# A change to a kernel

A Trainium2 kernel in raw Bass. Each change is traced through the code before it is run; then its result is given, and at the end why.

## The inputs

From the reference program:

~~~python
D_MODEL = 1024
BATCH = 1
SEQ = 256
DEPTH = 2
MIX_WIDTH = D_MODEL
GM_HEADS = 4
GM_WIDTH = MIX_WIDTH // 2
GM_HEAD_DIM = GM_WIDTH // GM_HEADS
GM_CHUNK = 128
GLA_HEADS = 4
GLA_WIDTH = MIX_WIDTH - GM_WIDTH
GLA_DV = GLA_WIDTH // GLA_HEADS
GLA_KEY_WIDTH = GLA_WIDTH // 2
GLA_DK = GLA_KEY_WIDTH // GLA_HEADS
GLA_GATE_RANK = 16
GLA_TAU = 16.0
GLA_CHUNK = 64
IN_COLS = 2 * GM_WIDTH + 2 * GLA_KEY_WIDTH + 2 * GLA_WIDTH + GLA_GATE_RANK
D_FF = 2816
N_EXPERTS = 8
TOP_K = 2
D_FF_EXPERT = 3584
N_DENSE = (DEPTH + 1) // 2
N_MOE = DEPTH // 2
LN_EPS = 1e-5
RMS_EPS = 1e-6
DEEPNORM_ALPHA = (2 * DEPTH) ** 0.25
DEEPNORM_BETA = (8 * DEPTH) ** -0.25
GRID_W = 64
HEAD_DIM = 64
A_HEADS = 8
A_KV_HEADS = 2
B_HEADS = 8
B_KV_HEADS = 2
C_HEADS = D_MODEL // HEAD_DIM
Q_BLOCK = 128
WINDOW = 128
NA_KH = 8
NA_KW = 16
MEM_TOKENS = 256
MEM_HEADS = 4
MEM_HEAD_DIM = D_MODEL // MEM_HEADS
D_FF_2 = 256 * ((8 * D_MODEL // 3 + 255) // 256)
ROPE_THETA = 10000.0
N_ODD = DEPTH // 2
def setup_inputs(seed=0):
    out = dict(first_inputs(seed))
    for name, value in second_inputs(seed + 1).items():
        if name != "x":
            out[name + "_2"] = value
    return out
def setup_inputs(seed=0):
    import zlib
    import numpy as np
    out = dict(_drawn_inputs(seed))
    spreads = {}
    factors = {'gm_ln_b': 8.0,
     'gla_ba': 4.957,
     'ab_q_gain_2': 8.0,
     'ab_k_gain_2': 8.0,
     'ab_sink_2': 8.0,
     'c_rpb_2': 8.0}
    for name, (base, spread) in spreads.items():
        noise = np.random.default_rng([zlib.crc32(name.encode()), seed]).standard_normal(out[name].shape)
        drawn = base * np.exp(spread * noise) if base else spread * noise
        out[name] = __import__('jax').numpy.asarray(drawn.astype(out[name].dtype))
    for name, factor in factors.items():
        out[name] = (out[name] * factor).astype(out[name].dtype)
    return out
~~~

## The kernel

This version passes the check below. Parts that the changes do not touch are left out, as marked.

~~~python
import numpy as np
import concourse.bass as bass
from concourse import mybir
P = 128
F32 = mybir.dt.float32
F32R = mybir.dt.float32r
ALU = mybir.AluOpType
ACT = mybir.ActivationFunctionType
AX = mybir.AxisListType
T = 256
TT = T // P
D = 1024
# ... lines 13 to 22 left out
D_FF, D_FFE, N_EXP = 2816, 3584, 8
FC = 256
HD = 64
# ... lines 26 to 37 left out
NQ = D_FFE // FE
RING = 9
MIX_RING = 6
SLOT = 2048
NFF = D_FF // FC
AHEAD = 4
# ... lines 44 to 46 left out
def build_constants():
    cols = []
# ... lines 49 to 73 left out
    return np.concatenate(cols, axis=1)
CONST_ARRAY = build_constants()
class Steps:
    def __init__(self, nc, name, counted, by=1):
# ... lines 78 to 81 left out
        self.by = by
    def step(self, *keys):
        self.value += self.by
        for key in keys:
            assert key not in self.made, key
            self.made[key] = self.value
        return self.sem, self.by
    def same(self, key, made):
        self.made[key] = self.made[made]
    def at(self, *key):
        if self.known:
            return self.sem, self.known[key]
        return self.sem, 1
# ... lines 95 to 98 left out
    def wait_ge(self, sem, value):
        if self.passed.get(sem, 0) < value:
            self.passed[sem] = value
            self.eng.wait_ge(sem, value)
class Program:
    def __init__(self, nc, a, out, counted):
# ... lines 105 to 109 left out
        self.t = self.steps("tensor_results")
        self.rounded = self.steps("weights_rounded")
        self.s = self.steps("scalar_results")
        self.split = self.steps("weights_split")
        self.v = self.steps("vector_results")
        self.g = self.steps("gpsimd_results")
        self.landed = self.landings("landed")
        self.x_landed = [self.steps(f"x_landed{tt}", 16) for tt in range(TT)]
# ... lines 118 to 123 stand in the diff
        self.stored = self.steps("stores", 16)
        self.place_memory()
        self.plan_slots()
    def steps(self, name, by=1):
        self.all_steps[name] = made = Steps(self.nc, name, self.counted, by)
        return made
    def landings(self, name):
        return [[self.steps(f"slot{i}{part}_{name}", 16) for part in ("", "h")] for i in range(RING)]
# ... lines 132 to 134 left out
        at = [base]
# ... lines 136 to 143 left out
        self.x_hi = put("x_hi", [P, KT, T], F32R)
        self.x_lo = put("x_lo", [P, KT, T], F32R)
        self.rows = put("x_rows", [P, TT, D])
# ... lines 147 to 150 left out
        self.cols = put("param_cols", [P, P])
# ... lines 152 to 162 left out
        self.sink = put("sink", [P, 8])
        self.minus_sink = put("minus_sink", [P, 8])
        self.zero = put("zero", [P, 1])
        self.gains = put("gains", [P, 2, HD])
# ... lines 167 to 171 left out
        self.raw, self.part_hi, self.part_lo, self.raw_hi = [], [], [], []
# ... lines 173 to 215 left out
        self.gla, _ = overlay([
            ("k_for_chunk", [P, NCH, 2, T], F32, None), ("scoresT", [P, TT, GLA_HEADS, T], F32, None),
            ("u", [P, TT, GM_W], F32, None), ("vg", [P, TT, GM_W], F32, None),
            ("v_gla", [P, TT, GLA_W], F32, None), ("silu_g", [P, TT, GLA_W], F32, None),
            ("q_heads", [P, 2, 2, T], F32, None), ("k_inv", [P, 2, T], F32, None),
            ("log_a", [P, 2, T], F32, None), ("tmp_a", [P, 2, T], F32, None),
# ... lines 222 to 238 left out
        self.ab, _ = overlay([
            ("qT", [P, KT, T], F32, None), ("cat_lo", [P, KT, T], F32R, None), ("kT", [P, 4, T], F32, None),
            ("proj", [P, TT, 1536], F32, None),
            ("p0", [P, TT, T], F32, None), ("p1", [P, TT, T], F32, None), ("p2", [P, TT, T], F32, None),
            ("p3", [P, TT, T], F32, None), ("p4", [P, TT, T], F32, None), ("p5", [P, TT, T], F32, None),
            ("pT0", [P, TT, T], F32, None), ("pT1", [P, TT, T], F32, None),
# ... lines 245 to 250 left out
        self.bank = [nc.alloc_psum_tensor(f"bank{i}", [P, 512], F32) for i in range(8)]
# ... lines 252 to 271 left out
        self.ring = Ring(self, self.landed, self.rounded, self.split)
        self.first_loads = {}
        for st, stage in enumerate(self.stages):
# ... lines 275 to 300 left out
        self.ring.place([st for st, stage in enumerate(self.stages) if stage[0] in ("gla", "ab", "c", "mem")],
                        [st for st, stage in enumerate(self.stages) if stage[0] == "moe"])
    def plan_attention(self, st, blocks, wo, last_head):
        n = 2 * len(blocks)
        self.ring.square_blocks(st, [(w, c, kh) for w, c in blocks for kh in range(2)]
                                + [(wo, c, kh) for kh in range(2) for c in (0, 512)])
# ... lines 307 to 315 left out
class Ring:
    def __init__(self, p, landed, rounded, split):
        self.p, self.landed, self.rounded, self.split = p, landed, rounded, split
        self.names, self.load, self.frees = [], {}, []
        self.slot, self.before = {}, {}
    def add(self, name, load):
        self.names.append(name)
        self.load[name] = load
    def square_blocks(self, st, blocks):
        for n, (w, col, kh) in enumerate(blocks):
            src = w[kh * 512:(kh + 1) * 512, col:col + 512].rearrange("(k p) n -> p k n", p=P)
            self.add((st, n), [("whole", src)])
    def up(self, st, q, w_gate, w_up, col):
        for kh in range(2):
# ... lines 330 to 343 left out
        for k, (q, tt) in enumerate(order):
# ... lines 345 to 349 left out
    def expert_chunks(self, st, times=1):
# ... lines 351 to 357 left out
        last = times * N_EXP * NQ - 1
# ... lines 359 to 371 left out
    def place(self, mixers, halves, slots=range(RING)):
# ... lines 373 to 413 left out
        for what, holder in coming:
            assert holder is not None or what in self.slot
    def where(self, name):
        i = self.slot[name]
        if isinstance(i, tuple):
            i, part = i
            return (self.p.raw, self.p.raw_hi)[part][i], self.landed[i][part]
        return self.p.raw[i], self.landed[i][0]
    def fetch(self, *names):
        p = self.p
        for name in names:
            raw, landed = self.where(name)
            if self.before[name] is not None:
                p.sp.wait_ge(*p.t.at(*self.before[name]))
            wide = raw[:, :].rearrange("p (k m n) -> p k m n", k=2, m=2)
            views = {
                "whole": raw[:, :].rearrange("p (k n) -> p k n", k=4),
                "gate": raw[:, :].rearrange("p (k m n) -> p k m n", k=4, m=2)[:, :, 0, :],
                "up": raw[:, :].rearrange("p (k m n) -> p k m n", k=4, m=2)[:, :, 1, :],
# ... lines 433 to 438 stand in the diff
        return [name for name in names if not isinstance(self.slot[name], tuple)]
    def round(self, *names):
        p = self.p
        for name in self.whole(names):
            i = self.slot[name]
            p.act.wait_ge(*self.landed[i][0].at(name, self.load[name][-1][0]))
            p.nc.scalar.activation(p.part_hi[i][:, :], p.raw[i][:, :], ACT.Copy).then_inc(*self.rounded.step((name,)))
    def subtract(self, *names):
        p = self.p
        for name in self.whole(names):
            i = self.slot[name]
# ... lines 450 to 455 stand in the diff
        self.p.pe.wait_ge(*landed.at(name, "wide_up"))
        return raw[:, :].rearrange("p (k m n) -> p k m n", k=2, m=2)
    def landed_down(self, st, q, d):
        name = (st, "down", q, d)
        raw, landed = self.where(name)
        self.p.pe.wait_ge(*landed.at(name, "rows"))
# ... lines 462 to 467 stand in the diff
    nc.tensor.matmul(out, stat_hi, move_hi, start=start, stop=False, skip_group_check=True)
    nc.tensor.matmul(out, stat_hi, move_lo, start=False, stop=False, skip_group_check=True)
    return nc.tensor.matmul(out, stat_lo, move_hi, start=False, stop=stop, skip_group_check=True)
def pe_turn_block(p, src, bank, *key):
    nc = p.nc
    for k in range(4):
        mm = nc.tensor.transpose(p.bank[bank][:, k * P:(k + 1) * P], src[:, k * P:(k + 1) * P], p.const("identity"))
    mm.then_inc(*p.t.step(key))
def pe_turn_rows(p, st, tt, halves=(0, 1)):
    for half in halves:
        p.pe.wait_ge(*p.v.at("rows", st, tt, half))
        pe_turn_block(p, p.rows[:, tt, half * 512:(half + 1) * 512], 2 * tt + half, "rows_turned", st, 2 * tt + half)
def pe_meanwhile(p, bank, n):
    for _ in range(n):
        p.nc.tensor.matmul(p.bank[bank][:, 0:P], p.const("identity"), p.const("identity"), start=True, stop=True,
                           skip_group_check=True)
def pe_four(p, out, hi, lo, kh, tt, w_hi, w_lo, start, stop):
    for k in range(4):
        kk = kh * 4 + k
        mm = product(p.nc, out, hi[:, kk, tt * P:(tt + 1) * P], lo[:, kk, tt * P:(tt + 1) * P],
# ... lines 488 to 493 stand in the diff
        slot = (st, n + kh)
        w_hi, w_lo = p.ring.ready(slot)
        if x:
            pe.wait_ge(*p.v.at("x", st, 2 * tt + kh))
        mm = pe_four(p, p.bank[bank][:, :], hi, lo, kh, tt, w_hi, w_lo, kh == 0, kh == 1)
        if kh == 0:
            if tt == 1:
                mm.then_inc(*p.t.step(("used", slot)))
            if between is not None:
                between()
    if tt == 1:
        mm.then_inc(*p.t.step((name, st, n, tt), ("used", slot)))
    else:
        mm.then_inc(*p.t.step((name, st, n, tt)))
def pe_transposed(p, st, n, banks, hi, lo, name):
    for kh in range(2):
        slot = (st, n + kh)
        w_hi, w_lo = p.ring.ready(slot)
        for b in range(2):
            for m in (2 * b, 2 * b + 1):
                for k in range(4):
                    kk = kh * 4 + k
# ... lines 516 to 520 left out
        if kh == 0:
            mm.then_inc(*p.t.step(("used", slot)))
        else:
            mm.then_inc(*p.t.step((name, st, n, 1), ("used", slot)))
def pe_transposed_part(p, st, n, b, bank, hi, lo, name, kh, m):
    slot = (st, n + kh)
    w_hi, w_lo = p.ring.ready(slot)
    for k in range(4):
        kk = kh * 4 + k
        w = slice(k * 512 + m * P, k * 512 + (m + 1) * P)
        mm = product(p.nc, p.bank[bank][:, (m % 2) * T:(m % 2 + 1) * T], w_hi[:, w], w_lo[:, w],
                     hi[:, kk, :], lo[:, kk, :], start=(kk == 0 and m % 2 == 0), stop=(kk == KT - 1))
# ... lines 533 to 542 left out
def pe_out_part(p, st, n, tt, half, kh, hi, lo, last):
    slot = (st, n)
    w_hi, w_lo = p.ring.ready(slot)
    mm = pe_four(p, p.bank[2 * tt + half][:, :], hi, lo, kh, tt, w_hi, w_lo, kh == 0, kh == 1)
# ... lines 547 to 553 left out
def pe_out_projection(p, st, n, hi, lo, early=False):
    following = p.stages[st + 1][0]
    for kh in range(2):
        for half in range(2):
            pe_out_part(p, st, n + 2 * kh + half, 0, half, kh, hi, lo, last=early and kh == 0)
    if following == "mem":
        p.pe.wait_ge(*p.small_landed[st + 1].at("mem"))
        for b in range(4):
            pe_turn_block(p, p.mem_row[:, b // 2, b % 2 * 512:(b % 2 + 1) * 512], 4 + b, "mem_turned", st + 1, b)
    for kh in range(1 if early else 0, 2):
        for half in range(2):
            if half == 1 and kh == 1 and following != "mem":
                pe_turn_rows(p, st, 0)
            pe_out_part(p, st, n + 2 * kh + half, 1, half, kh, hi, lo, last=True)
def pe_out_early(p, st, n, head, hi, lo, halves=(0, 1)):
    p.pe.wait_ge(*p.v.at("cat_parts", st, head))
# ... lines 570 to 581 stand in the diff
def pe_ffn_up(p, st, k, q, tt, kh):
    slot = (st, "up", q, kh)
    w_hi, w_lo = p.ring.ready(slot)
    p.pe.wait_ge(*p.v.at("x", st, 2 * tt + kh))
    mm = pe_four(p, p.bank[4 + k % 2][:, :], p.x_hi, p.x_lo, kh, tt, w_hi, w_lo, kh == 0, kh == 1)
# ... lines 587 to 589 left out
    if tt == 1:
        made.append(("used", slot))
# ... lines 592 to 599 left out
        mm = p.nc.tensor.transpose(p.bank[6 + k % 2][:, j * P:(j + 1) * P], p.h[k % 2][:, j * P:(j + 1) * P], p.const("identity"))
    mm.then_inc(*p.t.step(("h_turned", st, k)))
def pe_ffn_down(p, st, k, q, tt):
    slot = (st, "down", q)
    w_hi, w_lo = p.ring.ready(slot)
    p.pe.wait_ge(*p.v.at("hT", st, k))
    for j in range(2):
        for half in range(2):
            cols = slice(j * D + half * 512, j * D + (half + 1) * 512)
# ... lines 609 to 616 left out
def pe_tile_up(p, st, k, q, j, kh):
    slot = (st, "up", q, kh)
    w_hi, w_lo = p.ring.ready(slot)
    for tt in range(TT):
        p.pe.wait_ge(*p.v.at("x", st, 2 * tt + kh))
    for m in range(2):
        for k4 in range(4):
            kk = kh * 4 + k4
# ... lines 625 to 634 left out
def pe_tile_down(p, st, k, q, j):
    slot = (st, "down", q)
    w_hi, w_lo = p.ring.ready(slot)
    p.pe.wait_ge(*p.v.at("hT", st, k))
    for tt in range(TT):
        for half in range(2):
            cols = slice(j * D + half * 512, j * D + (half + 1) * 512)
# ... lines 642 to 647 left out
def pe_ffn(p, st):
    order = ffn_order()
    for k, (q, part) in enumerate(order):
# ... lines 651 to 656 left out
        if k == 1 and st:
            pe_turn_rows(p, st - 1, 1)
# ... lines 659 to 662 left out
    k = len(order) - 1
    pe_ffn_turn(p, st, k)
    if st + 1 < len(p.stages):
        pe_turn_rows(p, st, 0)
# ... lines 667 to 677 stand in the diff
    pe.wait_ge(*p.v.at("a_parts", st))
    for k in range(KT):
        mm = product(nc, p.bank[2][0:GLA_RANK, 0:T], g["a_hi"][:, k, :], g["a_lo"][:, k, :],
                     p.x_hi[:, k, :], p.x_lo[:, k, :], start=(k == 0), stop=(k == KT - 1))
# ... lines 682 to 686 left out
    for dt in range(2):
        mm = nc.tensor.matmul(p.bank[3][:, dt * T:(dt + 1) * T], g["wa2"][:, dt * P:(dt + 1) * P], p.small[0:GLA_RANK, 0:T],
                              start=True, stop=True, skip_group_check=True)
    mm.then_inc(*p.t.step(("z", st)))
    pe_transposed(p, st, 4, [0, 1], p.x_hi, p.x_lo, "qk")
    for tt in range(TT):
        pe.wait_ge(*p.s.at(("u", "vg")[tt], st, 0))
        pe_rows_block(p, st, 6, tt, 4 + tt, p.x_hi, p.x_lo, "v")
# ... lines 695 to 706 left out
        mm = nc.tensor.transpose(p.bank[6][:, h * P:(h + 1) * P], g["ws"][:, h, :], p.const("identity"))
# ... lines 708 to 711 left out
        for tt in range(TT):
# ... lines 713 to 716 left out
    def turn_cat(half, banks):
        for tt in range(TT):
            pe.wait_ge(*p.v.at("cat", st, half, tt))
            src = g["silu_g"] if half else g["u"]
            pe_turn_block(p, src[:, tt, :], banks[tt], "cat_turned", st, half, tt)
    pe.wait_ge(*p.s.at("vg", st, 1))
# ... lines 723 to 725 left out
    for tt in range(TT):
        for h in range(GLA_HEADS):
            for jt in range(tt + 1):
                mm = nc.tensor.matmul(p.bank[2 + tt][:, h * P:(h + 1) * P], g["scoresT"][:, jt, h, tt * P:(tt + 1) * P],
                                      g["v_gla"][:, jt, h * P:(h + 1) * P], start=(jt == 0), stop=(jt == tt),
                                      skip_group_check=True)
# ... lines 732 to 774 left out
def pe_weigh(p, st, heads, pT, item, after):
# ... lines 776 to 780 left out
    for j in range(heads[item[0]]["out"][2]):
        for kt in range(TT):
            for i in item:
                b, rows, parts = heads[i]["out"]
# ... lines 785 to 787 left out
def pe_attention(p, st, heads, items, prob, pT, meanwhile, idle=()):
# ... lines 789 to 804 left out
    for tt in range(TT):
        pe.wait_ge(*p.v.at("rotated", st, kind, tt))
    for tt in range(TT):
        mm = nc.tensor.transpose(p.bank[b][:, tt * P:(tt + 1) * P],
                                 p.ab[f"rot{kind}"][:, tt, 2 * tile:2 * tile + 2, :].rearrange("p h d -> p (h d)"),
                                 p.const("identity"))
# ... lines 811 to 865 left out
    for tt in range(TT):
# ... lines 867 to 869 left out
    for tt in range(TT):
# ... lines 871 to 903 left out
def pe_router(p, st):
# ... lines 905 to 907 left out
    for tt in range(TT):
# ... lines 909 to 926 left out
    nc.tensor.matmul(out[:, 0:2 * E].rearrange("p (t e) -> p t e", t=TT), strict, p.chosen[:, :, :], start=True, stop=False,
                     skip_group_check=True)
    nc.tensor.matmul(out[:, E:3 * E].rearrange("p (t e) -> p t e", t=TT), ones, p.chosen[:, 0:1, :].to_broadcast([P, TT, E]),
                     start=False, stop=False, skip_group_check=True)
    nc.tensor.matmul(out[:, 2 * E:3 * E], ones, p.chosen[:, 1, :], start=False, stop=True, skip_group_check=True).then_inc(
# ... lines 932 to 939 left out
        for tt in range(TT):
# ... lines 941 to 959 left out
        for tt in range(TT):
# ... lines 961 to 963 left out
def pe_pair_up(p, st, q, *key):
    xe = p.xe[q // NQ % 3]
    for kq in range(4):
        p.pe.wait_ge(*p.s.at("xe", q // NQ, kq // 2))
        w = p.ring.landed_up(st, q, kq)
        for k in range(2):
            kk = 2 * kq + k
# ... lines 971 to 975 left out
def pe_four_up(p, st, q):
    xe = p.xe[q // NQ % 3]
    for kq in range(4):
        w = p.ring.landed_up(st, q, kq)
        for k in range(2):
            kk = 2 * kq + k
# ... lines 982 to 989 left out
def pe_expert_turn(p, q):
# ... lines 991 to 995 left out
    for j in range(3):
        src = p.h[0][:, j * P:(j + 1) * P] if j < 2 else p.h[1][:, 0:P]
        mm = nc.tensor.transpose(p.bank[6][:, j * P:(j + 1) * P], src, p.const("identity"))
    mm.then_inc(*p.t.step(("h_turned", q)))
def pe_pair_down(p, st, q, frees=False):
# ... lines 1001 to 1017 left out
def pe_four_down(p, st, q, frees=True):
# ... lines 1019 to 1040 left out
    for tt in range(TT):
        mm = nc.tensor.transpose(p.bank[7][0:SLOTS, tt * P:(tt + 1) * P], p.pick(e, tt), p.const("identity"))
    mm.then_inc(*p.t.step(("pick_turned", e)))
SCATTER_BANK = {(0, 0): 2, (0, 1): 3, (1, 0): 7, (1, 1): 5}
def pe_scatter(p, e, count):
    pe, nc = p.pe, p.nc
    pe.wait_ge(*p.s.at("pickT", e))
    if e + 1 < count:
        last = gathered_with(e + 1, count)[-1]
        pe.wait_ge(*p.s.at("xe", last, 1))
    for half in range(2):
        pe.wait_ge(*p.v.at("y_lo", e, half))
        for tt in range(TT):
            b, cols = SCATTER_BANK[tt, half], slice(half * 512, (half + 1) * 512)
            nc.tensor.matmul(p.bank[b][:, :], p.pickT[0:SLOTS, tt, :], p.y_hi[:, cols], start=True, stop=False, skip_group_check=True)
            mm = nc.tensor.matmul(p.bank[b][:, :], p.pickT[0:SLOTS, tt, :], p.y_lo[:, cols], start=False, stop=True,
                                  skip_group_check=True)
            mm.then_inc(*p.t.step(("scattered", e, half, tt)))
def pe_experts(p, st, count, begun=False):
    last = count * NQ - 1
# ... lines 1061 to 1080 left out
            pe_gather(p, *group)
    pe_four_down(p, st, last, frees=False)
    pe_pair_down(p, st, last, frees=True)
    pe_meanwhile(p, 4, 9)
# ... lines 1085 to 1092 stand in the diff
                     p.bank[n][:, :].rearrange("p (k t) -> p k t", k=4), "x_hi", st, n)
def act_ahead(p, st, i, j):
    p.ring.round(*p.first_loads[st][i:j])
def dense_splits(p, st, k):
# ... lines 1097 to 1099 left out
    following = p.first_loads[st + 1] if st + 1 < len(p.stages) else []
# ... lines 1101 to 1108 left out
def act_ffn(p, st):
    act, nc = p.act, p.nc
    order = ffn_order()
    last = len(order) - 1
    for k, (q, tt) in enumerate(order):
# ... lines 1114 to 1128 left out
        if k == 0 and st:
            act_x(p, st, 1)
        if k == last and st + 1 < len(p.stages) and p.stages[st + 1][0] != "mem":
            act_x(p, st + 1, 0)
        p.ring.round(*late)
def act_gla(p, st, layer):
    act, nc, g = p.act, p.nc, p.gla
    slots = p.first_loads[st]
# ... lines 1137 to 1142 left out
        nc.scalar.activation(g["silu_g"][:, tt, :], p.bank[bank][:, :], ACT.Silu).then_inc(*p.s.step(("silu_g", st, tt)))
    def cat_high(half, banks):
        for tt in range(TT):
            act.wait_ge(*p.t.at("cat_turned", st, half, tt))
# ... lines 1147 to 1154 stand in the diff
    p.ring.round(slots[4])
    gelu("u", 0, 1, 6)
    p.ring.round(slots[5])
    gelu("vg", 2, 1, 7)
# ... lines 1159 to 1173 left out
    for tt in range(TT):
        act.wait_ge(*p.t.at("v", st, 6, tt))
        nc.scalar.activation(g["v_gla"][:, tt, :], p.bank[4 + tt][:, :], ACT.Copy).then_inc(*p.s.step(("v", st, tt)))
# ... lines 1177 to 1179 left out
    for jt in range(TT):
        for dt in range(2):
            i = slice(jt * P, T)
            src = p.bank[2 * jt + dt][:, :].rearrange("p (h i) -> p h i", h=2)
            nc.scalar.activation(g["scoresT"][:, jt, 2 * dt:2 * dt + 2, i], src[:, :, i], ACT.Copy).then_inc(
                *p.s.step(("scores", st, jt, dt)))
    act.wait_ge(*p.t.at("ws_turned", st))
    nc.scalar.activation(g["wsT"][:, :, :], p.bank[6][:, :].rearrange("p (h t) -> p h t", h=GM_HEADS), ACT.Copy).then_inc(
# ... lines 1188 to 1191 left out
    for tt in range(TT):
# ... lines 1193 to 1204 left out
def act_soft(p, st, heads, prob, i):
# ... lines 1206 to 1212 left out
    if hd["sink"] is not None:
        nc.scalar.activation(p.att_stats[:, i, 2, :], p.att_stats[:, i, 0, :], ACT.Exp, bias=hd["sink"]).then_inc(
            *p.s.step(("sink", st, i)))
def act_turned_p(p, st, pT, i):
# ... lines 1217 to 1220 left out
    p.nc.scalar.activation(pT[i % 2][:, :, :], p.bank[6 + i % 2][:, :].rearrange("p (k q) -> p k q", k=TT), ACT.Copy).then_inc(
# ... lines 1222 to 1264 left out
def act_ab(p, st):
# ... lines 1266 to 1279 left out
    act_x(p, st, 1)
# ... lines 1281 to 1286 left out
    p.ring.round(slots[6])
    proj(2, 0, 0)
    p.ring.round(slots[7])
    proj(2, 1, 1)
# ... lines 1291 to 1297 stand in the diff
                   3: lambda: (heads_turned(1, 2, 2), heads_turned(1, 3, 3)),
                   5: lambda: p.ring.round(slots[9])})
    act_out_projection(p, st)
def act_c(p, st):
    g = p.qkv
    slots = p.first_loads[st]
    act_value_rows(p, st, 0, 0, 0, 4)
    act_x(p, st, 1)
# ... lines 1306 to 1330 left out
    for tt in range(TT):
# ... lines 1332 to 1334 left out
    for tt in range(TT):
# ... lines 1336 to 1364 left out
def act_router(p, st):
# ... lines 1366 to 1369 left out
    for n in range(4):
        cols = slice(n % 2 * 512, (n % 2 + 1) * 512)
# ... lines 1372 to 1374 left out
    for n in range(4):
        x = p.rows[:, n // 2, n % 2 * 512:(n % 2 + 1) * 512]
        act.wait_ge(*p.s.at("copied", n))
        nc.scalar.activation(x, x, ACT.Copy, scale=alpha).then_inc(*p.s.step(("total", n)))
# ... lines 1379 to 1383 left out
        for half in range(2):
# ... lines 1385 to 1396 left out
def act_experts(p, st, count, following=None):
# ... lines 1398 to 1407 left out
    def y_high(e):
        if e:
            act.wait_ge(*p.t.at("scattered", e - 1, 1, 1))
        for half in range(2):
            cols = slice(half * 512, (half + 1) * 512)
# ... lines 1413 to 1416 left out
    for q in range(count * NQ):
# ... lines 1418 to 1438 left out
        if following is not None and q == count * NQ - 2:
            act_ahead(p, following, 2, 3)
# ... lines 1441 to 1448 left out
        if c == 4 and group or c == 5 and len(group) == 2:
            act_expert_rows(p, group, c - 4)
    y_four(count - 1)
    y_pair(count - 1)
# ... lines 1453 to 1460 stand in the diff
        dve_low(p, p.x_lo[:, at[0], at[1]], p.bank[n][:, :].rearrange("p (k t) -> p k t", k=4), p.x_hi[:, at[0], at[1]], "x", st, n)
def dve_ahead(p, st, i, j):
    p.ring.subtract(*p.first_loads[st][i:j])
def dve_sum(p, st, tt):
    dve, nc = p.dve, p.nc
    eps, alpha = p.stages[st][4:6]
    for half in range(2):
        x = p.rows[:, tt, half * 512:(half + 1) * 512]
# ... lines 1469 to 1472 left out
    for half in range(2):
# ... lines 1474 to 1484 left out
def dve_norm(p, st, tt):
    dve, nc = p.dve, p.nc
    dve.wait_ge(*p.gain_landed.at("bias", st))
    for half in range(2):
        cols = slice(half * 512, (half + 1) * 512)
        x = p.rows[:, tt, cols]
        nc.vector.scalar_tensor_tensor(out=x, in0=x, scalar=p.mv[:, tt, 0:1], in1=p.gain[:, 0, cols],
                                       op0=ALU.subtract, op1=ALU.mult).then_inc(*p.v.step(("centred", st, tt, half)))
        dve.wait_ge(*p.g.at("rstd", st, tt))
        dve.wait_ge(*p.v.at("centred", st, tt, half))
        nc.vector.scalar_tensor_tensor(out=x, in0=x, scalar=p.rstd[:, tt:tt + 1], in1=p.gain[:, 1, cols],
                                       op0=ALU.mult, op1=ALU.add).then_inc(*p.v.step(("rows", st, tt, half)))
# ... lines 1497 to 1499 left out
def dve_ffn(p, st):
    dve, nc = p.dve, p.nc
    order = ffn_order()
    last = len(order) - 1
    final = st + 1 == len(p.stages)
    for k, (q, tt) in enumerate(order):
# ... lines 1506 to 1526 left out
        if k == last and not final:
            dve_x(p, st + 1, 0)
        p.ring.subtract(*late)
    dve_rows(p, st, 1)
def dve_gla(p, st, layer):
    dve, nc, g = p.dve, p.nc, p.gla
    slots = p.first_loads[st]
# ... lines 1534 to 1536 left out
    def value_stats(tt):
        dve.wait_ge(*p.s.at("vg", st, tt))
        for h in range(GM_HEADS):
            made = nc.vector.bn_stats(vst[:, tt, h, 0:6], g["vg"][:, tt, h * P:(h + 1) * P])
        made.then_inc(*p.v.step(("v_stats", st, tt)))
        dve.wait_ge(*p.v.at("v_stats", st, tt))
        for h in range(GM_HEADS):
            made = nc.vector.bn_aggr(vst[:, tt, h, 6:8], vst[:, tt, h, 0:6])
# ... lines 1545 to 1552 stand in the diff
    value_stats(0)
    dve.wait_ge(*p.t.at("a_low_rank", st))
    nc.vector.tensor_copy(p.small[0:GLA_RANK, 0:T], p.bank[2][0:GLA_RANK, 0:T]).then_inc(*p.v.step(("a_low_rank", st)))
    if st == 0:
        dve.wait_ge(*p.t.at("columns"))
        nc.vector.tensor_copy(p.cols[:, :], p.bank[3][:, 0:P]).then_inc(*p.v.step(("columns",)))
# ... lines 1559 to 1561 left out
    for dt in range(2):
        c = 8 + 2 * layer + dt
        made = nc.vector.tensor_scalar(log_a[:, dt, :], p.bank[3][:, dt * T:(dt + 1) * T], p.cols[:, c:c + 1], None, ALU.add)
# ... lines 1565 to 1567 left out
    p.ring.subtract(slots[6])
    dve.wait_ge(*p.s.at("ln_z", st))
    dve.wait_ge(*p.v.at("z_min", st))
    nc.vector.tensor_tensor(log_a[:, :, :], log_a[:, :, :], tmp[:, :, :], ALU.subtract).then_inc(*p.v.step(("log_a", st)))
# ... lines 1572 to 1616 left out
    for tt in range(TT):
        for h in range(GM_HEADS):
            cols = slice(h * P, (h + 1) * P)
            made = nc.vector.tensor_scalar(g["vg"][:, tt, cols], g["vg"][:, tt, cols], vst[:, tt, h, 6:7],
                                           rs[:, tt, h:h + 1], ALU.subtract, ALU.mult)
# ... lines 1622 to 1624 left out
    for tt in range(TT):
# ... lines 1626 to 1630 left out
    def cat(half):
        for tt in range(TT):
            for h in range(GLA_HEADS):
                cols = slice(h * P, (h + 1) * P)
# ... lines 1635 to 1644 left out
        for tt in range(TT):
# ... lines 1646 to 1660 left out
def dve_out_projection(p, st):
    dve_ahead(p, st + 1, 0, 2)
    if p.stages[st + 1][0] == "mem":
        for n in range(4):
            tt, half = divmod(n, 2)
            hi = p.mem_hi[:, half * 4:half * 4 + 4, tt * P:(tt + 1) * P]
# ... lines 1667 to 1679 left out
def dve_bias(p, st, heads, scale, prob, i):
# ... lines 1681 to 1687 left out
    for qt in range(TT):
        bias = hd["bias"](qt)
        rows = lambda ap: ap.rearrange("p (m w) -> p m w", w=bias.shape[2])
# ... lines 1691 to 1695 left out
def dve_normalize(p, st, heads, prob, i):
# ... lines 1697 to 1699 left out
    if heads[i]["sink"] is not None:
        dve.wait_ge(*p.s.at("sink", st, i))
# ... lines 1702 to 1724 left out
def dve_ab(p, st):
# ... lines 1726 to 1739 left out
    def turn(kind, tt, h0, h1, cos, sin):
        x = heads[kind][:, tt, h0:h1, :]
        halves = lambda ap: ap.rearrange("p h (m d) -> p h m d", m=2)
# ... lines 1743 to 1820 left out
def dve_router(p, st):
# ... lines 1822 to 1856 left out
    nc.vector.tensor_tensor(top[:, 2:4], top[:, 2:4], top[:, 0:2], ALU.subtract).then_inc(*p.v.step(("top_difference",)))
# ... lines 1858 to 1878 left out
    for tt in range(TT):
# ... lines 1880 to 1890 left out
    for tt in range(TT):
# ... lines 1892 to 1894 left out
def dve_experts(p, st, count, first=0, following=None):
    dve, nc = p.dve, p.nc
    def add(e, halves=range(TT)):
# ... lines 1898 to 1900 left out
        for tt in halves:
# ... lines 1902 to 1920 left out
    def y_low(e):
        for half in range(2):
            cols = slice(half * 512, (half + 1) * 512)
# ... lines 1924 to 1927 left out
    for q in range(count * NQ):
# ... lines 1929 to 1943 left out
        if following is not None and q == count * NQ - 2:
            dve_ahead(p, following, 1, 3)
# ... lines 1946 to 1956 left out
    if following is not None:
        dve_rows(p, st, 0)
    add(count - 1, (1,))
def pool_load(p, landed, name, dst, src):
# ... lines 1961 to 1976 stand in the diff
        pool.wait_ge(*p.v.at("rows", st - 1, 1, 1))
    if p.stages[st][0] == "moe":
        pool.wait_ge(*p.t.at("four_up", NQ * N_EXP - 1))
    for i, (name, src) in enumerate((("gain", gain), ("bias", bias))):
        p.nc.gpsimd.dma_start(p.gain[:, i, :], src.partition_broadcast(P)).then_inc(*p.gain_landed.step((name, st)))
# ... lines 1982 to 1986 left out
def pool_gla_loads(p, st, layer):
    a, g, small = p.a, p.gla, p.small_landed[st]
    if st:
        p.pool.wait_ge(*p.t.at("acc", st - 1, 1, 1))
    pool_load(p, small, "a_raw", g["a_raw"][:, :, :], a["w_in"][layer][:, 2560:2576].rearrange("(k p) n -> p k n", p=P))
    pool_load(p, small, "wa2", g["wa2"][:, :], a["gla_wa2"][layer])
    pool_load(p, small, "ws", g["ws"][:, :, :], a["gm_ws"][layer].rearrange("h t s -> t h s"))
    pool_load(p, small, "gm_g", g["gm_g"][:, :], a["gm_ln_g"][layer].partition_broadcast(P))
    pool_load(p, small, "gm_b", g["gm_b"][:, :], a["gm_ln_b"][layer].partition_broadcast(P))
def pool_gla(p, st, layer):
# ... lines 1997 to 2008 left out
    for tt in range(TT):
        nc.gpsimd.tensor_tensor(g["vg"][:, tt, :], g["vg"][:, tt, :], g["gm_g"][:, :], ALU.mult).then_inc(
            *p.g.step(("v_gained", st, tt)))
        pool.wait_ge(*p.g.at("v_gained", st, tt))
        nc.gpsimd.tensor_tensor(g["vg"][:, tt, :], g["vg"][:, tt, :], g["gm_b"][:, :], ALU.add).then_inc(
# ... lines 2014 to 2023 left out
    for tt in range(TT):
# ... lines 2025 to 2030 left out
def pool_router(p, st):
    pool, nc = p.pool, p.nc
    pool.wait_ge(*p.t.at("cat_turned", st - 1, 1, 1))
    pool_load(p, p.small_landed[st], "router", p.router_raw[:, :, :], p.a["router_w"][0].rearrange("(k p) e -> p k e", p=P))
    nc.gpsimd.memset(p.before_me[:, :, :], 1.0).then_inc(*p.g.step(("before_me_ones",)))
    pool.wait_ge(*p.g.at("before_me_ones"))
    strict = p.before_me[:, 0, :]
    nc.gpsimd.affine_select(out=strict, in_=strict, compare_op=ALU.is_gt, fill=0.0, base=0, pattern=[[1, P]],
                            channel_multiplier=-1).then_inc(*p.g.step(("before_me",)))
# ... lines 2040 to 2046 stand in the diff
        gain = p.gains[:, part, :].unsqueeze(1).to_broadcast([P, TT, HD])
        cos, sin = (p.const(f"{f}_2d").rearrange("p (t d) -> p t d", t=TT) for f in ("cos", "sin"))
        nc.gpsimd.tensor_tensor(gained[:, part, 0, :, :], cos, gain, ALU.mult)
        made = nc.gpsimd.tensor_tensor(halves(gained[:, part, 1, :, :]), halves(sin), halves(gain)[:, :, ::-1, :], ALU.mult)
    made.then_inc(*p.g.step(("gained", st)))
    for tt in range(TT):
        pool.wait_ge(*p.v.at("mean_square", st, tt))
        pool_power(p, p.inv[:, tt * NH:(tt + 1) * NH], p.minus_half[:, 0:NH], "head_rstd", st, tt)
def pool_c(p, st):
    pool, nc, bias = p.pool, p.nc, p.qkv["bias"]
    pool_load(p, p.small_landed[st], "bias", bias[:, :, :, :], p.a["c_rpb_2"][:, :, :, :])
    pool.wait_ge(*p.small_landed[st].at("bias"))
    for h in range(C_HEADS):
        view = bias[:, h, :, :]
        nc.gpsimd.tensor_scalar(view, view, HD ** 0.5, None, ALU.mult).then_inc(*p.g.step(("wide_bias", st, h)))
        pool.wait_ge(*p.g.at("wide_bias", st, h))
        nc.gpsimd.tensor_tensor(
            view, view, p.const("neighbours").unsqueeze(1).to_broadcast([P, BIAS_ROWS, GRID_W]), ALU.add).then_inc(
            *p.g.step(("bias", st, h)))
def pool_mem(p, st):
    last = MIX_LAST[p.stages[st - 1][0]]
    p.pool.wait_ge(*p.t.at("weighed", st - 1, last))
    pool_load(p, p.small_landed[st], "mem", p.mem_row[:, :, :], p.a["mem_2"][0].rearrange("(t p) d -> p t d", p=P))
MIX_LAST = {"ab": 15, "c": 15, "mem": 3}
def ab_heads(p, st):
# ... lines 2072 to 2075 left out
    for kind in range(2):
        for h in range(8):
            rows = slice((h % 2) * HD, (h % 2 + 1) * HD)
            kv, tile = h // 4, kind * 4 + h // 2
            at = kind * 768 + 640 + kv * HD
            heads.append(dict(
# ... lines 2082 to 2084 left out
                sink=p.sink[:, h:h + 1] if kind else None, minus_sink=p.minus_sink[:, h:h + 1],
# ... lines 2086 to 2088 left out
def c_heads(p, st):
    g = p.qkv
    heads = []
    for h in range(C_HEADS):
        rows = slice((h % 2) * HD, (h % 2 + 1) * HD)
# ... lines 2094 to 2111 left out
    for st in stages:
        kind, which = p.stages[st][:2]
# ... lines 2114 to 2124 left out
    for st in stages:
        kind, which = p.stages[st][:2]
# ... lines 2127 to 2137 left out
    for st in stages:
        kind, which = p.stages[st][:2]
# ... lines 2140 to 2150 left out
    for st in stages:
        kind, which = p.stages[st][:2]
# ... lines 2153 to 2169 left out
def sync_store(p, st):
    sp, nc = p.sp, p.nc
    for tt in range(TT):
        for half in range(2):
            sp.wait_ge(*p.v.at("rows", st, tt, half))
            cols = slice(half * 512, (half + 1) * 512)
            nc.sync.dma_start(p.out[0, tt * P:(tt + 1) * P, cols], p.rows[:, tt, cols]).then_inc(*p.stored.step((tt, half)))
    sp.wait_ge(*p.stored.at(1, 1))
def experts_again(p, st):
# ... lines 2179 to 2192 left out
    again.expert_chunks(st, times=2)
# ... lines 2194 to 2196 left out
        back.load[name], back.slot[name], back.before[name] = p.ring.load[name], p.ring.slot[name], None
    with nc.If(more > 0):
        for q in queues:
# ... lines 2200 to 2203 left out
            for name in held:
                q.wait_ge(*p.ring.where(name)[1].at(name, p.ring.load[name][-1][0]))
        p.t, p.s, p.v, p.ring = t, s, v, again
        for i in (1, 2):
            nc.vector.tensor_scalar(p.place[:, i, :, :], p.place[:, 0, :, :], float(i * SLOTS), None, ALU.subtract).then_inc(
# ... lines 2209 to 2222 left out
        back.fetch(*held)
        for q in queues:
            q.wait_ge(*p.s.at("xe", 2 * N_EXP, 1))
            for name in held:
                q.wait_ge(*back.where(name)[1].at(name, back.load[name][-1][0]))
        p.ring = back
# ... lines 2229 to 2231 left out
    p.t, p.s, p.v, p.ring = kept
    for q, was in zip(queues, passed):
        q.passed = was
def build_program(nc, args, out, counted):
    p = Program(nc, args, out, counted)
    moe = [st for st, stage in enumerate(p.stages) if stage[0] == "moe"][0]
    before, behind = range(0, moe), range(moe + 1, len(p.stages))
# ... lines 2239 to 2271 stand in the diff
    p.ring.fetch(*p.ring.names[early:])
    sync_store(p, len(p.stages) - 1)
    pe_experts(p, moe, N_EXP, begun=True)
    pe_meanwhile(p, 4, 16)
    pe_turn_rows(p, moe, 0, (0,))
    pe_meanwhile(p, 4, 3)
    pe_turn_rows(p, moe, 0, (1,))
# ... lines 2279 to 2281 left out
    act_x(p, moe + 1, 0)
    scalar_program(p, behind)
    dve_experts(p, moe, N_EXP, following=moe + 1)
    dve_x(p, moe + 1, 0)
# ... lines 2286 to 2301 left out
    at = ((i(C_HEADS, 2) * n_dr + NA_KH - 1 - 2 - i(2, 0) + i(BIAS_ROWS, 3)) * n_dc + NA_KW - GRID_W + i(GRID_W, 1) + i(GRID_W, 4))
    return np.ascontiguousarray(rpb[..., ::-1].reshape(-1)[at].reshape(P, C_HEADS, BIAS_ROWS, GRID_W))
def kernel(**inputs):
# ... lines 2305 to 2316 left out
    for _ in range(2):
        nc = _bacc.Bacc("TRN2", target_bir_lowering=False, num_devices=1)
        args = {}
        for name in _INS + ["consts"]:
            a = arrays[f"in_{name}_dram"]
            args[name] = nc.dram_tensor(f"in_{name}_dram", a.shape, mybir.dt.from_np(a.dtype), kind="ExternalInput").ap()
# ... lines 2323 to 2326 left out
~~~

## The check

Each version is built for the chip and then run in the instruction-level simulator with its race detector on. The run must end, and the outputs must be finite and agree with the reference within bounds. A version can fail by a data race, a semaphore race, a deadlock, NaN or inf, wrong values, a read of memory that it has not written, or a refusal by the build. The simulator fills memory that was never written with NaN and refuses most reads of bytes that still belong to an earlier tile.

## Change 1, to the kernel above

~~~diff
--- before.py
+++ after.py
@@ -118,6 +118,7 @@
         self.identity_landed = self.steps("identity_landed", 16)
         self.const_landed = self.steps("consts_landed", 16)
         self.rows_landed = self.steps("param_rows_landed", 16)
+        self.heads_landed = self.steps("head_params_landed", 16)
         self.small_landed = {st: self.steps(f"small_landed{st}", 16) for st in (0, 2, 3, 6, 9, 10)}
         self.norm_g_landed = self.steps("norm_gain_landed", 16)
         self.gain_landed = self.steps("gains_landed", 16)
@@ -433,6 +434,7 @@
                 "wide_gate": wide[:, :, 0, :], "wide_up": wide[:, :, 1, :],
                 "rows": raw[:, :].rearrange("p (j n) -> p j n", j=2),
             }
+            views["lower"], views["upper"] = views["whole"][:, 0:2, :], views["whole"][:, 2:4, :]
             for view, src in self.load[name]:
                 p.nc.sync.dma_start(views[view], src).then_inc(*landed.step((name, view)))
     def whole(self, names):
@@ -450,6 +452,23 @@
             p.dve.wait_ge(*self.rounded.at(name))
             p.nc.vector.tensor_tensor(p.part_lo[i][:, :], p.raw[i][:, :], p.part_hi[i][:, :].bitcast(F32),
                                       ALU.subtract).then_inc(*self.split.step((name,)))
+    def in_halves(self, names):
+        for name in names:
+            (_, src), = self.load[name]
+            self.load[name] = [("lower", src[:, 0:2, :]), ("upper", src[:, 2:4, :])]
+    def round_half(self, name, half):
+        p = self.p
+        i = self.slot[name]
+        cols = slice(half * SLOT // 2, (half + 1) * SLOT // 2)
+        p.act.wait_ge(*self.landed[i][0].at(name, ("lower", "upper")[half]))
+        p.nc.scalar.activation(p.part_hi[i][:, cols], p.raw[i][:, cols], ACT.Copy).then_inc(*self.rounded.step((name, half)))
+    def subtract_half(self, name, half):
+        p = self.p
+        i = self.slot[name]
+        cols = slice(half * SLOT // 2, (half + 1) * SLOT // 2)
+        p.dve.wait_ge(*self.rounded.at(name, half))
+        p.nc.vector.tensor_tensor(p.part_lo[i][:, cols], p.raw[i][:, cols], p.part_hi[i][:, cols].bitcast(F32),
+                                  ALU.subtract).then_inc(*self.split.step((name, half), *([(name,)] if half else [])))
     def landed_up(self, st, q, kq):
         name = (st, "up", q, kq)
         raw, landed = self.where(name)
@@ -462,6 +481,8 @@
         return raw[:, :].rearrange("p (j n) -> p j n", j=2)
     def ready(self, name):
         self.p.pe.wait_ge(*self.split.at(name))
+        return self.parts(name)
+    def parts(self, name):
         i = self.slot[name]
         return self.p.part_hi[i], self.p.part_lo[i]
 def product(nc, out, stat_hi, stat_lo, move_hi, move_lo, start=False, stop=False):
@@ -488,6 +509,24 @@
                      w_hi[:, k * 512:(k + 1) * 512], w_lo[:, k * 512:(k + 1) * 512],
                      start=(start and k == 0), stop=(stop and k == 3))
     return mm
+def pe_four_halves(p, slot, out, hi, lo, kh, start, stop):
+    pe = p.pe
+    for half in range(2):
+        pe.wait_ge(*p.ring.split.at(slot, half))
+        w_hi, w_lo = p.ring.parts(slot)
+        for k in range(2 * half, 2 * half + 2):
+            kk = kh * 4 + k
+            mm = product(p.nc, out, hi[:, kk, 0:P], lo[:, kk, 0:P],
+                         w_hi[:, k * 512:(k + 1) * 512], w_lo[:, k * 512:(k + 1) * 512],
+                         start=(start and k == 0), stop=(stop and k == 3))
+    return mm
+def pe_first_rows(p, n, bank, name, between=None):
+    for kh in range(2):
+        p.pe.wait_ge(*p.v.at("x", 0, kh))
+        mm = pe_four_halves(p, (0, n + kh), p.bank[bank][:, :], p.x_hi, p.x_lo, kh, kh == 0, kh == 1)
+        if kh == 0 and between is not None:
+            between()
+    mm.then_inc(*p.t.step((name, 0, n, 0)))
 def pe_rows_block(p, st, n, tt, bank, hi, lo, name, x=False, between=None):
     pe = p.pe
     for kh in range(2):
@@ -570,12 +609,15 @@
     for half in halves:
         pe_out_part(p, st, n + half, 1, half, 0, hi, lo, last=False)
 def pe_start(p):
+    p.pe.wait_ge(*p.g.at("warm"))
+    for _ in range(14):
+        p.nc.tensor.matmul(p.bank[7][:, 0:P], p.cols[:, :], p.cols[:, :], start=True, stop=True, skip_group_check=True)
     p.pe.wait_ge(*p.identity_landed.at("identity"))
-    for n in range(4):
-        p.pe.wait_ge(*p.x_landed[n // 2].at("x"))
-        pe_turn_block(p, p.rows[:, n // 2, n % 2 * 512:(n % 2 + 1) * 512], n, "rows_turned", -1, n)
+    for half in range(2):
+        p.pe.wait_ge(*p.x_landed[0].at("x", half))
+        pe_turn_block(p, p.rows[:, 0, half * 512:(half + 1) * 512], half, "rows_turned", -1, half)
 def pe_columns(p):
-    p.pe.wait_ge(*p.rows_landed.at("k_gain"))
+    p.pe.wait_ge(*p.rows_landed.at("gla_ba"))
     mm = p.nc.tensor.transpose(p.bank[3][:, 0:P], p.params[:, :], p.const("identity"))
     mm.then_inc(*p.t.step(("columns",)))
     p.pe.wait_ge(*p.v.at("columns"))
@@ -667,11 +709,19 @@
     pe_ffn_down(p, st, k, *order[k])
 def pe_gla(p, st, layer):
     pe, nc, g = p.pe, p.nc, p.gla
-    def second_rows(*halves):
+    def second_rows(half):
         if st:
-            pe_turn_rows(p, st - 1, 1, halves)
-    pe_rows_block(p, st, 0, 0, 4, p.x_hi, p.x_lo, "u", x=True)
-    pe_rows_block(p, st, 2, 0, 5, p.x_hi, p.x_lo, "vg", between=lambda: second_rows(0))
+            pe_turn_rows(p, st - 1, 1, (half,))
+        else:
+            pe.wait_ge(*p.x_landed[1].at("x"))
+            pe_turn_block(p, p.rows[:, 1, half * 512:(half + 1) * 512], 2 + half, "rows_turned", -1, 2 + half)
+    if st:
+        pe_rows_block(p, st, 0, 0, 4, p.x_hi, p.x_lo, "u", x=True)
+        pe_rows_block(p, st, 2, 0, 5, p.x_hi, p.x_lo, "vg", between=lambda: second_rows(0))
+    else:
+        pe_first_rows(p, 0, 4, "u")
+        pe_first_rows(p, 2, 5, "vg")
+        second_rows(0)
     second_rows(1)
     pe_rows_block(p, st, 0, 1, 6, p.x_hi, p.x_lo, "u", x=True)
     pe_rows_block(p, st, 2, 1, 7, p.x_hi, p.x_lo, "vg")
@@ -1085,8 +1135,8 @@
     pe_scatter(p, count - 1, count)
 def act_high_and(p, dst, src, *key):
     p.nc.scalar.activation(dst, src, ACT.Copy).then_inc(*p.s.step(key))
-def act_x(p, st, tt):
-    for half in range(2):
+def act_x(p, st, tt, halves=(0, 1)):
+    for half in halves:
         n = 2 * tt + half
         p.act.wait_ge(*p.t.at("rows_turned", st - 1, n))
         act_high_and(p, p.x_hi[:, half * 4:half * 4 + 4, tt * P:(tt + 1) * P],
@@ -1147,8 +1197,7 @@
             act_high_and(p, g["cat_hi"][:, half * 4:half * 4 + 4, tt * P:(tt + 1) * P],
                          p.bank[banks[tt]][:, :].rearrange("p (k t) -> p k t", k=4), "cat_hi", st, half, tt)
     gelu("u", 0, 0, 4)
-    if st:
-        act_x(p, st, 1)
+    act_x(p, st, 1)
     gelu("vg", 2, 0, 5)
     act.wait_ge(*p.small_landed[st].at("gm_b"))
     act_high_and(p, g["a_hi"][:, :, :], g["a_raw"][:, :, :], "a_hi", st)
@@ -1291,7 +1340,7 @@
     for tile in range(6):
         heads_turned(0, tile, 4 + tile % 4)
     p.ring.round(slots[8])
-    act.wait_ge(*p.rows_landed.at("k_gain"))
+    act.wait_ge(*p.heads_landed.at("k_gain"))
     act_attention(p, st, ab_heads(p, st), PAIRS, p.prob(g), [g["pT0"], g["pT1"]], g["cat_hi"],
                   {1: lambda: (heads_turned(1, 4, 2), heads_turned(1, 5, 3)),
                    2: lambda: (heads_turned(1, 0, 2), heads_turned(1, 1, 3)),
@@ -1453,8 +1502,8 @@
     y_high(count - 1)
 def dve_low(p, dst, src, high, *key):
     p.nc.vector.tensor_tensor(dst, src, high.bitcast(F32), ALU.subtract).then_inc(*p.v.step(key))
-def dve_x(p, st, tt):
-    for half in range(2):
+def dve_x(p, st, tt, halves=(0, 1)):
+    for half in halves:
         n = 2 * tt + half
         at = slice(half * 4, half * 4 + 4), slice(tt * P, (tt + 1) * P)
         p.dve.wait_ge(*p.s.at("x_hi", st, n))
@@ -1545,8 +1594,7 @@
         made.then_inc(*p.v.step(("v_mean_var", st, tt)))
         dve.wait_ge(*p.v.at("v_mean_var", st, tt))
         nc.vector.tensor_scalar(rs[:, tt, :], vst[:, tt, :, 7], LN_EPS, None, ALU.add).then_inc(*p.v.step(("v_eps_added", st, tt)))
-    if st:
-        dve_x(p, st, 1)
+    dve_x(p, st, 1)
     dve.wait_ge(*p.s.at("a_hi", st))
     dve_low(p, g["a_lo"][:, :, :], g["a_raw"][:, :, :], g["a_hi"][:, :, :], "a_parts", st)
     p.ring.subtract(slots[4], slots[5])
@@ -1961,16 +2009,22 @@
     p.nc.gpsimd.dma_start(dst, src).then_inc(*landed.step((name,)))
 def pool_start(p):
     pool, nc, a = p.pool, p.nc, p.a
+    nc.gpsimd.memset(p.cols[:, :], 0.0).then_inc(*p.g.step(("warm",)))
     nc.gpsimd.memset(p.params[:, :], 0.0).then_inc(*p.g.step(("params_zero",)))
     nc.gpsimd.memset(p.minus_half[:, :], -0.5).then_inc(*p.g.step(("minus_half",)))
     nc.gpsimd.memset(p.zero[:, :], 0.0).then_inc(*p.g.step(("zero",)))
     pool.wait_ge(*p.g.at("params_zero"))
     pool.wait_ge(*p.g.at("minus_half"))
+    last = p.first_loads[0][2]
+    pool.wait_ge(*p.landed[p.ring.slot[last]][0].at(last, "upper"))
+    pool_gla_loads(p, 0, 0)
     pool_load(p, p.rows_landed, "gm_bs", p.params[0:8, :], a["gm_bs"].rearrange("l h t -> (l h) t"))
     pool_load(p, p.rows_landed, "gla_ba", p.params[8:12, :], a["gla_ba"].rearrange("l (k p) -> (l k) p", p=P))
-    pool_load(p, p.rows_landed, "sink", p.sink[:, :], a["ab_sink_2"][0].partition_broadcast(P))
-    pool_load(p, p.rows_landed, "q_gain", p.gains[:, 0, :], a["ab_q_gain_2"][0].partition_broadcast(P))
-    pool_load(p, p.rows_landed, "k_gain", p.gains[:, 1, :], a["ab_k_gain_2"][0].partition_broadcast(P))
+def pool_head_params(p):
+    a = p.a
+    pool_load(p, p.heads_landed, "sink", p.sink[:, :], a["ab_sink_2"][0].partition_broadcast(P))
+    pool_load(p, p.heads_landed, "q_gain", p.gains[:, 0, :], a["ab_q_gain_2"][0].partition_broadcast(P))
+    pool_load(p, p.heads_landed, "k_gain", p.gains[:, 1, :], a["ab_k_gain_2"][0].partition_broadcast(P))
 def pool_gain(p, st):
     pool, (gain, bias) = p.pool, p.stages[st][2:4]
     if st:
@@ -2040,7 +2094,7 @@
 def pool_ab(p, st):
     pool, nc, gained = p.pool, p.nc, p.gained
     pool.wait_ge(*p.t.at("acc", st - 1, 1, 1))
-    pool.wait_ge(*p.rows_landed.at("k_gain"))
+    pool.wait_ge(*p.heads_landed.at("k_gain"))
     nc.gpsimd.tensor_scalar(p.minus_sink[:, :], p.sink[:, :], -1.0, None, ALU.mult).then_inc(*p.g.step(("minus_sink", st)))
     halves = lambda ap: ap.rearrange("p t (m d) -> p t m d", m=2)
     for part in range(2):
@@ -2239,33 +2293,42 @@
     early = p.ring.names.index(p.first_loads[moe][0]) + 2 * RING
     names = p.ring.names
     eye = CONST["identity"][1]
-    x = lambda tt: nc.sync.dma_start(p.rows[:, tt, :], args["x"][0, tt * P:(tt + 1) * P, :]).then_inc(*p.x_landed[tt].step(("x",)))
-    x(0)
+    x = args["x"]
+    p.ring.in_halves(names[0:AHEAD])
     nc.sync.dma_start(p.consts[:, 0:eye], args["consts"][:, 0:eye]).then_inc(*p.identity_landed.step(("identity",)))
-    p.ring.fetch(names[0])
-    x(1)
+    for half in range(2):
+        cols = slice(half * 512, (half + 1) * 512)
+        nc.sync.dma_start(p.rows[:, 0, cols], x[0, 0:P, cols]).then_inc(*p.x_landed[0].step(("x", half)))
+        if half == 0:
+            p.ring.fetch(names[0])
     p.ring.fetch(*names[1:4])
+    nc.sync.dma_start(p.rows[:, 1, :], x[0, P:2 * P, :]).then_inc(*p.x_landed[1].step(("x",)))
     nc.sync.dma_start(p.consts[:, eye:], args["consts"][:, eye:]).then_inc(*p.const_landed.step(("consts",)))
     p.ring.fetch(*names[4:early])
     pe_start(p)
     tensor_program(p, before)
     pe_router(p, moe)
-    act_x(p, 0, 0)
-    act_ahead(p, 0, 0, 1)
-    act_x(p, 0, 1)
-    act_ahead(p, 0, 1, AHEAD)
+    act_x(p, 0, 0, (0,))
+    p.ring.round_half(names[0], 0)
+    act_x(p, 0, 0, (1,))
+    p.ring.round_half(names[0], 1)
+    for name in names[1:AHEAD]:
+        p.ring.round_half(name, 0)
+        p.ring.round_half(name, 1)
     scalar_program(p, before)
     act_router(p, moe)
-    dve_x(p, 0, 0)
-    dve_ahead(p, 0, 0, 1)
-    dve_x(p, 0, 1)
-    dve_ahead(p, 0, 1, AHEAD)
+    dve_x(p, 0, 0, (0,))
+    p.ring.subtract_half(names[0], 0)
+    dve_x(p, 0, 0, (1,))
+    p.ring.subtract_half(names[0], 1)
+    for name in names[1:AHEAD]:
+        p.ring.subtract_half(name, 0)
+        p.ring.subtract_half(name, 1)
     vector_program(p, before)
     dve_router(p, moe)
     pool_start(p)
-    p.pool.wait_ge(*p.landed[p.ring.slot[names[2]]][0].at(names[2], "whole"))
-    pool_gla_loads(p, 0, 0)
     pool_gain(p, 0)
+    pool_head_params(p)
     gpsimd_program(p, before)
     p.pe.wait_ge(*p.s.at("copied", 3))
     experts_again(p, moe)
~~~

### Trace

1. The hunks, in order.
- A new 16-step semaphore `heads_landed`.
- `fetch` gains views "lower" (k 0:2) and "upper" (k 2:4) of a raw slot.
- `in_halves`, `round_half` and `subtract_half` work on 1024-column halves of raw/part_hi/part_lo. `ready` is split into `ready` and `parts`.
- `pe_four_halves` and `pe_first_rows` handle stage 0, tt 0, in banks 4 and 5.
- `pe_start` gets 14 warm matmuls on `p.cols` into bank 7, and now turns only tt 0, into banks 0 and 1. `pe_columns` waits for "gla_ba".
- `pe_gla`: for stage 0 the second rows turn into banks 2 and 3 after the first products.
- `act_x` and `dve_x` take `halves`, and tt 1 moves inside `act_gla` and `dve_gla` for stage 0.
- `act_ab` and `pool_ab` wait on `heads_landed`.
- `pool_start` memsets `cols`, waits for a landed "upper", issues the gla loads, then the params. The head params move out.
- `build_program`: x row tile 0 arrives as two DMAs on `x_landed[0]`, and the first four ring names arrive as two DMAs each.

2. `heads_landed`: three DMAs, "sink", "q_gain" and "k_gain", reach 16, 32 and 48. Both waits name "k_gain", so 48. That is the full total of everything ever put on this semaphore, so no partial mix can satisfy it. `rows_landed` keeps "gm_bs" and "gla_ba", and the wait is 32 of 32. That closes in the same way.

3. Half views: "whole" is `p (k n) -> p k n` with k=4 and n=512, so `[:, 0:2, :]` is columns 0 to 1023. `cols = slice(half * SLOT // 2, (half + 1) * SLOT // 2)` gives 0:1024 and 1024:2048. The source `src[:, 0:2, :]` has shape [128, 2, 512], which matches. In `pe_four_halves`, half 0 takes k 0,1 (columns 0 to 1023) and half 1 takes k 2,3. Start falls on k 0 of kh 0 and stop on k 3 of kh 1. The data geometry is right.

4. Keys: `round_half` makes `(name, half)` and `subtract_half` waits `rounded.at(name, half)`. `split.step` makes `(name, 0)`, then `(name, 1)` and `(name,)`. `pe_four_halves` waits `split.at(slot, half)`, and the tt 1 block goes through `ready`, which waits `split.at(name)`. All are made. `pool_start` waits for "upper" of names[2], value 32, and `in_halves(names[0:AHEAD])` covers it, given that these are the first square blocks. `pe_first_rows` steps `(name, 0, n, 0)`, the key the gelu side expects. "used" is still made only by the tt 1 pass, the last reader.

5. Can stage 0 deadlock? ScalarE does x half 0, round names[0] half 0, x half 1, round half 1, then names 1 to 3, then gelu u on tt 0. PE needs x_lo n=0, split (name0, 0) and (name0, 1), then x n=1 and name1. VectorE produces these in the same order as ScalarE. PE then makes ("u",0,0,0), the names 2 and 3 products, and turns the second rows. ScalarE's `act_x(p, st, 1)` waits only on those turns, which come before PE's `x=True` block waiting for x n=2,3. PE's names 2,3 products need nothing that ScalarE does after gelu u. No cycle appears in the printed lines.

6. Warm matmuls: `p.cols` is zeroed by `memset(p.cols...)`, which steps "warm", and PE waits for it, so the read is of written bytes. VectorE later writes `p.cols` after waiting `t.at("columns")`, attached to a later PE instruction. The Trainium skill page on TensorE says matmuls complete in program order, so the warm reads are finished by then. Bank 7 has no reader before PE's own `vg` product there, and each matmul has start=True. The operands are fp32 in SBUF and legal.

7. Banks 2 and 3: the second rows land there, and ScalarE and VectorE read them for x n=2,3. PE next writes bank 2 with the low-rank product and bank 3 with z or columns. Before them, `pe_rows_block(p, st, 0, 1, 6, ..., x=True)` waits v "x" n=2 and n=3, whose subtraction follows x_hi. That ordering closes it.

8. Row tile 0 loads. The loop issues `nc.sync.dma_start(p.rows[:, 0, cols], ...).then_inc(*p.x_landed[0].step(("x", half)))` for half 0 and 1. The known values are 16 and 32. Between them comes only `p.ring.fetch(names[0])`, whose first load has no predecessor to wait for. So both DMAs are in flight with nothing holding the second back.
PE does `p.pe.wait_ge(*p.x_landed[0].at("x", half))`: value 16 for half 0, then `pe_turn_block` reads rows columns 0:512. Must the first 16 increments be those of half 0? Each [128, 512] transfer runs on 16 SDMA engines, each posting +1. The Trainium skill page on DMA says completion is not FIFO per issuing engine, and that two DMAs in flight on one semaphore can pass the earlier wait with the later one's increments. Ten engines of half 0 plus six of half 1 make 16 while six engines' partitions of half 0 are still outstanding. The wait can be met by different increments. The question stays open against the code and becomes a finding.

9. Is there any other ordering that rescues it? `identity_landed` is another semaphore and covers only the constants. Nothing on SP waits between the halves. The old code had one DMA per `x_landed[tt]`, so its 16 was a full total. `x_landed[1]` still has one DMA and is sound.

10. The same form is in the ring. `fetch` issues "lower" then "upper" back to back on `landed[i][0]`, values 16 and 32. `round_half(name, 0)` waits for 16 with "upper" unheld, for names 0 to 3. The old `round` waited on `self.load[name][-1][0]`, the last load, hence the total. Four more waits have the fault of step 8. The waits for 32 are sound, since a refill of the slot is held behind its use on PE.

11. Pool order: the wait on names[2] "upper" depends only on SP DMAs. `pool_gla_loads(p, 0, 0)` has no wait when st is 0, and the params follow the "params_zero" wait. `p.gains` and `p.sink` are read only after `heads_landed` reaches 48. This closes.

12. Weighing: geometry, keys, banks and progress hold. The fault is the intermediate waits at 16 on semaphores that two unordered DMAs raise together, first at `x_landed[0]` on PE and then at `landed[i][0]` on ScalarE. It stands in the program on every schedule as an ambiguous wait, whatever the data turn out to be. A data race on rows or raw would be its consequence. The forecast is a semaphore race, first met at the start of the kernel. What leaves some room is whether the detector treats DMAs of one queue as ordered.

Verdict before the run: it fails with a semaphore race (chance of passing: 22 in 100).

### Result

The version failed with a semaphore race.

~~~text
SemaphoreRace: PE (I-390) waits for semaphore $124 x_landed0 >= 16, which can be met by SP (I-190) (incremented it to 16) and also by SP (I-193) (incremented it to 32): on hardware the wait may pass after either.
~~~

## Trying a fix

Step 8 found this: PE (I-390) waits for x_landed0 >= 16, while SP's I-190 and I-193, the two column-half loads of row tile 0, raise it to 16 and 32 unordered. Step 10's four lower/upper ring pairs have the same fault; every half needs its own full total.

~~~diff
--- before.py
+++ after.py
@@ -116,4 +116,5 @@
         self.landed = self.landings("landed")
         self.x_landed = [self.steps(f"x_landed{tt}", 16) for tt in range(TT)]
+        self.x_right_landed = self.steps("x_right_landed", 16)
         self.identity_landed = self.steps("identity_landed", 16)
         self.const_landed = self.steps("consts_landed", 16)
@@ -437,5 +438,6 @@
             views["lower"], views["upper"] = views["whole"][:, 0:2, :], views["whole"][:, 2:4, :]
             for view, src in self.load[name]:
-                p.nc.sync.dma_start(views[view], src).then_inc(*landed.step((name, view)))
+                made = self.lower_landed[name] if view == "lower" else landed
+                p.nc.sync.dma_start(views[view], src).then_inc(*made.step((name, view)))
     def whole(self, names):
         return [name for name in names if not isinstance(self.slot[name], tuple)]
@@ -454,4 +456,5 @@
                                       ALU.subtract).then_inc(*self.split.step((name,)))
     def in_halves(self, names):
+        self.lower_landed = {name: self.p.steps(f"lower{n}_landed", 16) for n, name in enumerate(names)}
         for name in names:
             (_, src), = self.load[name]
@@ -461,5 +464,6 @@
         i = self.slot[name]
         cols = slice(half * SLOT // 2, (half + 1) * SLOT // 2)
-        p.act.wait_ge(*self.landed[i][0].at(name, ("lower", "upper")[half]))
+        landed = self.landed[i][0] if half else self.lower_landed[name]
+        p.act.wait_ge(*landed.at(name, ("lower", "upper")[half]))
         p.nc.scalar.activation(p.part_hi[i][:, cols], p.raw[i][:, cols], ACT.Copy).then_inc(*self.rounded.step((name, half)))
     def subtract_half(self, name, half):
@@ -615,5 +619,5 @@
     p.pe.wait_ge(*p.identity_landed.at("identity"))
     for half in range(2):
-        p.pe.wait_ge(*p.x_landed[0].at("x", half))
+        p.pe.wait_ge(*(p.x_landed[0], p.x_right_landed)[half].at("x", half))
         pe_turn_block(p, p.rows[:, 0, half * 512:(half + 1) * 512], half, "rows_turned", -1, half)
 def pe_columns(p):
@@ -2299,5 +2303,6 @@
     for half in range(2):
         cols = slice(half * 512, (half + 1) * 512)
-        nc.sync.dma_start(p.rows[:, 0, cols], x[0, 0:P, cols]).then_inc(*p.x_landed[0].step(("x", half)))
+        nc.sync.dma_start(p.rows[:, 0, cols], x[0, 0:P, cols]).then_inc(
+            *(p.x_landed[0], p.x_right_landed)[half].step(("x", half)))
         if half == 0:
             p.ring.fetch(names[0])
~~~

Each early wait now counts the only load on its semaphore, or the slot's first load before any refill. A refill waits for PE's use, which follows both halves' splits, so it cannot disturb the counts. Five semaphores are added, against the 256 on the core, of which some are reserved; their present use is not fully printed. A second fault hidden behind the first message remains possible, though steps 5 to 7 and 11 close the other orders. Chance of passing: 84 in 100.

The patched version passed the check.

The run confirms that no race is reported once the halves are apart; it was not run on a chip. The patch cures all five pairs, the one on `x_landed[0]` and the four in the ring, and adds no waits; it gives up five semaphores, no overlap. "every half needs its own full total" is too strong: the waits at 32 were sound, and "upper" stays on `landed[i][0]`, shared with refills. That a refill follows PE's use rests partly on left-out `place`. The ring hunks were not tested alone.

## Why change 1 failed

The rule comes from the Trainium skill's DMA page: completion is not FIFO per issuing engine, and a DMA's increments come singly from its SDMA engines, so a wait below the total of two DMAs in flight does not say which has landed. Before the change each of these waits named a full total or the slot's last load. On a chip, PE could transpose partitions of `p.rows` that have not landed, so a run could be harmed (not run).

The trace in hindsight. The forecast was right, by the right cause. Steps 8 and 9 decided it: a wait at 16 with two unheld DMAs behind it, and no order that rescues it. Step 10's count of four holds: names 0 to 3, one "lower" wait at 16 each; no run showed that fault by itself, and the patched version no longer has it. The result settles step 12's doubt for this wait: the detector does not take the increments of these two DMAs of one queue, on one semaphore, as ordered. Step 11's claim about readers of `p.gains` and `p.sink` rests partly on left-out lines.

To carry over. When one DMA is split in two so that its first half can be used sooner, check that the early wait is not on a semaphore the second, unheld DMA also raises. A wait at 16 of 32 does not identify the first piece.
